# Hybrid transformer layer: gated delta-rule and causal attention heads, MLP, gated embedding

A Trainium2 kernel in Tile, and a series of changes to it. Each change is traced through the code, then its result is given.

The kernel normalises and transposes four 128-row blocks of x, then runs every projection as three float32r matmuls on high and low parts of both operands. Four delta-rule heads (`gdn_head`, `scan`, `finish`) and four causal softmax heads (`moba_head`) fill `mixT`, which feeds the output projection, a squared-ReLU MLP and a tanh-gated embedding. TensorE writes PSUM tiles from four tags, `mm`, `tr`, `lv` and `mo`, with two one-bank slots each; ScalarE and VectorE evacuate them into SBUF, and GpSimd does the `pow` steps. SBUF tiles share slots by tag, among them `qF` and `AT` with three, `u0` with four and `B` with sixteen. Semaphores are derived from tile accesses, and a tile waits for its slot until an earlier holder's last access has run.

## The inputs

The reference program's inputs, by name, type and shape:

~~~text
x: float32 [1, 512, 1024]
p: float32 [1, 1, 512, 256]
w_in: float32 [1, 1024, 3592]
conv_w: float32 [1, 4, 1536]
a_log: float32 [1, 4]
dt_bias: float32 [1, 4]
gdn_norm_w: float32 [1, 128]
w_out: float32 [1, 1024, 1024]
attn_pre_norm: float32 [1, 1024]
attn_post_norm: float32 [1, 1024]
mlp_pre_norm: float32 [1, 1024]
mlp_post_norm: float32 [1, 1024]
w_up: float32 [1, 1024, 4096]
w_down: float32 [1, 4096, 1024]
w_ple: float32 [1, 256, 1024]
w_ple_gate: float32 [1, 1024, 1024]
~~~

## The kernel

This version passes the check below.

~~~python
from contextlib import ExitStack
import numpy as np
import concourse.bass as bass
import concourse.tile as tile
from concourse import mybir
from concourse._compat import with_exitstack
F32 = mybir.dt.float32
F32R = mybir.dt.float32r
AF = mybir.ActivationFunctionType
ALU = mybir.AluOpType
AX = mybir.AxisListType.X
P = 128
T = 512
NT = T // P
D = 1024
KT = D // P
H = 4
DH = 128
FF = 4096
PLE = 256
EPS = 1e-6
ATT_SCALE = DH ** -0.5
C_Z = 1536
C_BA = 2048
C_MV = 2056
C_MQ = 2568
C_MK = 3080
BLK = 32
LVL = (32, 64)
K_ID = 0
K_TRI = 128
K_ONE = 256
K_LVL = 384
K_NEG = K_LVL + len(LVL) * 128
K_NGT = K_NEG + 128
K_END = K_NGT + 128
def constants():
    r = np.arange(P)
    c = np.zeros((P, K_END), np.float32)
    c[:, K_ID:K_ID + P] = np.eye(P)
    c[:, K_TRI:K_TRI + P] = r[:, None] <= r[None, :]
    c[:, K_ONE:K_ONE + P] = 1.0
    low = lambda s: (r[:, None] // (2 * s) == r[None, :] // (2 * s)) & (r[:, None] // s % 2 == 1) & (r[None, :] // s % 2 == 0)
    for i, s in enumerate(LVL):
        c[:, K_LVL + i * P:K_LVL + (i + 1) * P] = low(s)
    c[:, K_NEG:K_NEG + P] = np.where(r[None, :] > r[:, None], -3.0e38, 0.0)
    c[:, K_NGT:K_NGT + P] = np.where(r[None, :] < r[:, None], -3.0e38, 0.0)
    return c
def rope():
    inv = np.float32(500000.0) ** (-np.arange(16, dtype=np.float32) * np.float32(2.0 / 32))
    ang = np.arange(T, dtype=np.float32)[None, :] * inv[:, None].astype(np.float32)
    cos, sin = np.cos(ang), np.sin(ang)
    return np.concatenate([np.tile(np.concatenate([cos, cos]), (H, 1)), np.tile(np.concatenate([-sin, sin]), (H, 1))], 1)
@with_exitstack
def hybrid_layer(ctx: ExitStack, tc: tile.TileContext, x, p, w_in, w_out, w_up, w_down, w_ple, w_gate,
                 norms, small, consts, rot, out):
    nc = tc.nc
    PS = bass.MemoryType.PSUM
    cp = ctx.enter_context(tc.tile_pool(name="cp", bufs=1))
    wp = ctx.enter_context(tc.tile_pool(name="wp", bufs=1))
    act = ctx.enter_context(tc.tile_pool(name="act", bufs=1))
    ph2 = ExitStack()
    ps = ctx.enter_context(tc.tile_pool(name="ps", bufs=1, space=PS))
    def pmm(name):
        return ps.tile([P, 512], F32, tag="mm", bufs=2, name=name)
    def ptr(name):
        return ps.tile([P, 512], F32, tag="tr", bufs=2, name=name)
    def plv(name):
        return ps.tile([P, 512], F32, tag="lv", bufs=2, name=name)
    def pmo(name):
        return ps.tile([P, 512], F32, tag="mo", bufs=2, name=name)
    turn_no = [0]
    def pany(name):
        turn_no[0] += 1
        return (pmm, plv, pmo)[turn_no[0] % 3](name)
    def j4(ap):
        return ap.rearrange("p (j c) -> p j c", j=4)
    def bc(ap):
        return ap[:, None, :].to_broadcast([P, 4, ap.shape[-1]])
    def col(ap):
        return ap[:, :, None].to_broadcast([P, ap.shape[1], P])
    ph1 = ExitStack()
    e = ph1.enter_context(tc.tile_pool(name="e", bufs=1))
    kc = cp.tile([P, K_END], F32, name="kc")
    sm = cp.tile([P, 57], F32, name="sm")
    nw0 = e.tile([P, D], F32, name="nw0")
    x_h = [e.tile([P, D], F32, tag="x", bufs=4, name=f"x{t}") for t in range(NT)]
    load_x = lambda t: nc.sync.dma_start(x_h[t], x[t * P:(t + 1) * P, :])
    p_in = e.tile([P, NT, PLE], F32, name="p_in")
    nc.sync.dma_start(kc[:, K_ID:K_ID + P], consts[:, K_ID:K_ID + P])
    nc.sync.dma_start(p_in, p.rearrange("(t q) c -> q t c", q=P))
    warm = cp.tile([P, 1], F32, name="warm")
    nc.vector.memset(warm, 0.0)
    nc.scalar.activation(warm, warm, AF.Square)
    ident = kc[:, K_ID:K_ID + P]
    tri = kc[:, K_TRI:K_TRI + P]
    ones = kc[:, K_ONE:K_ONE + P]
    lvl = [kc[:, K_LVL + i * P:K_LVL + (i + 1) * P] for i in range(len(LVL))]
    neg = kc[:, K_NEG:K_NEG + P]
    ngt = kc[:, K_NGT:K_NGT + P]
    conv_w = sm[:, 0:48].rearrange("p (f i) -> p f i", i=4)
    gnorm = sm[:, 48:49]
    alog = sm[:, 49:53]
    dtb = sm[:, 53:57]
    half = cp.tile([P, 16], F32, name="half")
    nc.gpsimd.memset(half, -0.5)
    root = cp.tile([P, 4], F32, name="root")
    nc.gpsimd.memset(root, 0.5)
    def rsqrt(dst, ss, scale, n, eps=EPS):
        nc.gpsimd.tensor_scalar(dst, ss, scale, eps, op0=ALU.mult, op1=ALU.add)
        nc.gpsimd.tensor_tensor(dst, dst, half[:, :n], op=ALU.pow)
    more, loads = None, []
    def load_w(src, k0, nk, cols, name):
        n = nk * cols
        raw = wp.tile([P, 1040], F32, tag="raw", bufs=3, name=f"{name}_r")
        own = more and len(loads) % 8 > 3
        loads.append(name)
        hi = (more if own else wp).tile([P, 1040], F32R, tag="hi", bufs=4, name=f"{name}_h")
        lo = (more if own else wp).tile([P, 1040], F32R, tag="lo", bufs=4, name=f"{name}_l")
        nc.sync.dma_start(raw[:, :n].rearrange("p (k c) -> p k c", k=nk),
                          src[k0 * P:(k0 + nk) * P, :].rearrange("(k p) c -> p k c", p=P))
        nc.scalar.copy(hi[:, :n], raw[:, :n])
        nc.vector.tensor_sub(lo[:, :n], raw[:, :n], hi[:, :n].bitcast(F32))
        return (hi[:, :n].rearrange("p (k c) -> p k c", k=nk), lo[:, :n].rearrange("p (k c) -> p k c", k=nk))
    def load_chunk(src, cols, name, nk=KT):
        per = min(nk, 1024 // cols if cols <= 512 else 2)
        got = []
        for k0 in range(0, nk, per):
            hi, lo = load_w(src, k0, per, cols, f"{name}_{k0}")
            got += [(hi[:, i, :], lo[:, i, :]) for i in range(per)]
        return got
    def load_rows(src, name, order):
        got = {}
        for k0 in order:
            hi, lo = load_w(src, k0, 2, 512, f"{name}_{k0}")
            for i in range(2):
                got[k0 + i] = (hi[:, i, :], lo[:, i, :])
        return got
    def mm3(dst, l, r, start, stop, w_right=False):
        nc.tensor.matmul(dst, l[0], r[0], start=start, stop=False)
        ops = [(l[0], r[1]), (l[1], r[0])]
        for i, (a, b) in enumerate(ops[::-1] if w_right else ops):
            nc.tensor.matmul(dst, a, b, start=False, stop=stop and i == 1)
    def split_act(name, tag):
        return (act.tile([P, 512], F32R, tag=tag, bufs=16, name=f"{name}h"),
                act.tile([P, 512], F32R, tag=tag, bufs=16, name=f"{name}l"))
    def split_big(name):
        return (act.tile([P, KT, T], F32R, tag="Ah", bufs=1, name=f"{name}h"),
                act.tile([P, KT, T], F32R, tag="Al", bufs=1, name=f"{name}l"))
    def put_split(dst, src):
        nc.scalar.copy(dst[0], src)
        nc.vector.tensor_sub(dst[1], src, dst[0].bitcast(F32))
    def transpose_in(u, dst, t, name):
        for q in range(2):
            pt = ptr(f"{name}{t}_{q}")
            for i in range(4):
                k = 4 * q + i
                nc.tensor.transpose(pt[:, i * P:(i + 1) * P], u[:, k * P:(k + 1) * P], ident)
            s = (slice(None), slice(4 * q, 4 * q + 4), slice(t * P, (t + 1) * P))
            put_split((dst[0][s], dst[1][s]), j4(pt))
    uT = split_big("uT")
    dr = ctx.enter_context(tc.tile_pool(name="dr", bufs=1, space=bass.MemoryType.DRAM))
    hf = lambda i: slice(i * 512, (i + 1) * 512)
    wl = [load_chunk(w_ple[:, hf(i)], 512, f"wl{i}", nk=2) for i in range(2)]
    load_x(0)
    nc.sync.dma_start(nw0, norms[0:1, :].to_broadcast([P, D]))
    wv = []
    for t in range(NT):
        wv += load_chunk(w_in[t * 256:(t + 1) * 256, C_BA:C_BA + 520], 520, f"wv{t}", nk=2)
        if t == 0:
            load_x(1)
        if t == 1:
            load_x(2)
            load_x(3)
    nc.sync.dma_start(sm, small)
    nc.sync.dma_start(kc[:, P:], consts[:, P:])
    tk = lambda t: slice(t * P, (t + 1) * P)
    ple = dr.tile([2, T, 512], F32, name="ple")
    pT = [e.tile([P, 2, T], F32R, name=n) for n in ("pTh", "pTl")]
    for t in range(NT):
        pt = ptr(f"ppt{t}")
        for k in range(2):
            nc.tensor.transpose(pt[:, tk(k)], p_in[:, t, tk(k)], ident)
        put_split((pT[0][:, :, tk(t)], pT[1][:, :, tk(t)]), pt[:, 0:2 * P].rearrange("p (k c) -> p k c", k=2))
    def embed(i):
        for t in range(NT):
            pt = pany(f"pl{i}_{t}")
            for k in range(2):
                mm3(pt, (pT[0][:, k, tk(t)], pT[1][:, k, tk(t)]), wl[i][k], k == 0, k == 1, True)
            s = e.tile([P, 512], F32, tag="pl", bufs=8, name=f"pls{i}_{t}")
            (nc.vector.tensor_copy if t % 2 else nc.scalar.copy)(s, pt)
            nc.sync.dma_start(ple[i, tk(t), :], s)
    for t in range(NT):
        ss = e.tile([P, 1], F32, tag="s1", bufs=4, name=f"ss{t}")
        u = e.tile([P, D], F32, tag="u", bufs=2, name=f"u{t}")
        nc.scalar.activation(u, x_h[t], AF.Square, accum_out=ss)
        r = e.tile([P, 1], F32, tag="r1", bufs=4, name=f"r{t}")
        rsqrt(r, ss, 1.0 / D, 1)
        nc.vector.scalar_tensor_tensor(u, x_h[t], r, nw0, op0=ALU.mult, op1=ALU.mult)
        transpose_in(u, uT, t, "ut")
    for i in range(2):
        embed(i)
    ph1.close()
    g = ph2.enter_context(tc.tile_pool(name="g", bufs=1, reuse_waits="tile"))
    ba = g.tile([P, NT, 8], F32, name="ba")
    mov = g.tile([P, NT, 512], F32, name="mov")
    for t in range(NT):
        pts = []
        for a in (0, 260):
            pt = pany(f"wv{t}_{a}")
            for k in range(KT):
                mm3(pt[:, :260], (uT[0][:, k, tk(t)], uT[1][:, k, tk(t)]), (wv[k][0][:, a:a + 260], wv[k][1][:, a:a + 260]),
                    k == 0, k == KT - 1, True)
            pts.append(pt)
        nc.vector.tensor_copy(ba[:, t, :], pts[0][:, 0:8])
        nc.scalar.copy(mov[:, t, 0:252], pts[0][:, 8:260])
        nc.scalar.copy(mov[:, t, 252:512], pts[1][:, 0:260])
    n16 = lambda name: g.tile([P, H, NT], F32, name=name)
    beta, gg, e1, e2, zz, pp = (n16(n) for n in ("beta", "gg", "e1", "e2", "zz", "pp"))
    ba_t = ba.rearrange("p t c -> p c t")
    nc.scalar.activation(e1, ba_t[:, 0:4, :], AF.Exp, scale=-1.0)
    nc.vector.tensor_scalar_add(e1, e1, 1.0)
    nc.vector.reciprocal(beta, e1)
    dtb4 = dtb[:, :, None].to_broadcast([P, H, NT])
    nc.vector.tensor_add(gg, ba_t[:, 4:8, :], dtb4)
    nc.vector.scalar_tensor_tensor(e1, gg, -1.0, gg, op0=ALU.mult, op1=ALU.max)
    nc.scalar.activation(e1, e1, AF.Exp, scale=-1.0)
    nc.vector.tensor_scalar_add(e2, e1, 2.0)
    nc.vector.reciprocal(e2, e2)
    nc.vector.tensor_mul(e1, e1, e2)
    nc.vector.tensor_mul(zz, e1, e1)
    nc.vector.tensor_scalar(pp, zz, 1.0 / 17, None, op0=ALU.mult)
    for c in (15, 13, 11, 9, 7, 5, 3, 1):
        nc.vector.scalar_tensor_tensor(pp, pp, 1.0 / c, zz if c > 1 else e1, op0=ALU.add, op1=ALU.mult)
    nc.vector.tensor_scalar(gg, gg, 0.0, 0.5, op0=ALU.max, op1=ALU.mult)
    nc.vector.tensor_add(pp, pp, gg)
    ea = g.tile([P, H], F32, name="ea")
    nc.scalar.activation(ea, alog, AF.Exp)
    nc.vector.tensor_scalar_mul(ea, ea, -2.0)
    gpad = g.tile([P, P], F32, name="gpad")
    nc.gpsimd.memset(gpad, 0.0)
    nc.vector.tensor_mul(gpad[:, 0:16].rearrange("p (h t) -> p h t", h=H), pp, ea[:, :, None].to_broadcast([P, H, NT]))
    def proj_conv(c, h, y):
        f = c * 4 + h
        w = load_chunk(w_in[:, f * P:(f + 1) * P], P, f"w{c}{h}")
        pm = pmm(f"pc{c}{h}")
        for k in range(KT):
            mm3(pm, w[k], (uT[0][:, k, :], uT[1][:, k, :]), k == 0, k == KT - 1)
        nc.scalar.activation(y, pm, AF.Copy, scale=conv_w[:, f, 3:4])
        for i in (1, 2, 3):
            nc.vector.scalar_tensor_tensor(y[:, i:], pm[:, :T - i], conv_w[:, f, 3 - i:4 - i], y[:, i:],
                                           op0=ALU.mult, op1=ALU.add)
        th = g.tile([P, T], F32, tag="F", bufs=3, name=f"th{c}{h}")
        nc.scalar.activation(th, y, AF.Tanh, scale=0.5)
        nc.vector.scalar_tensor_tensor(y, th, 1.0, y, op0=ALU.add, op1=ALU.mult)
    def turned(src, name):
        pt = ptr(name)
        for j in range(4):
            nc.tensor.transpose(pt[:, tk(j)], src[:, tk(j)], ident)
        return pt
    def sumsq(src, dst, name):
        for j in range(4):
            jk = g.tile([P, P], F32, tag="junk", bufs=2, name=f"{name}{j}")
            nc.scalar.activation(jk, src[:, tk(j)], AF.Square, accum_out=dst[:, j:j + 1])
    small4 = lambda name: g.tile([P, 4], F32, name=name)
    XX = [g.tile([P, 16, P], F32, tag="X", bufs=2, name=n) for n in ("XT", "X")]
    for x_ in XX:
        nc.gpsimd.memset(x_, 0.0)
    scr = dr.tile([16, 4, BLK, BLK], F32, name="scr")
    scx = dr.tile([2, 16, 4, BLK, BLK], F32, name="scx")
    gc, gl, eg, dk, neg_eg = (g.tile([P, 16], F32, name=n) for n in ("gc", "gl", "eg", "dk", "neg_eg"))
    hs = lambda h: slice(4 * h, 4 * h + 4)
    E = []
    def decays():
        pg = plv("pgc")
        nc.tensor.matmul(pg[:, 0:P], tri, gpad, start=True, stop=True)
        nc.tensor.matmul(pg[:, P:2 * P], ones, gpad, start=True, stop=True)
        nc.vector.tensor_copy(gc, pg[:, 0:16])
        nc.vector.tensor_copy(gl, pg[:, P:P + 16])
        nc.vector.tensor_sub(dk, gl, gc)
        nc.scalar.activation(dk, dk, AF.Exp)
        nc.scalar.activation(eg, gc, AF.Exp)
        nc.scalar.activation(gl, gl, AF.Exp)
        nc.vector.tensor_scalar_mul(neg_eg, eg, -1.0)
        for h in range(H):
            pG = plv(f"pG{h}")
            for j in range(4):
                nc.tensor.transpose(pG[:, tk(j)], gc[:, 4 * h + j:4 * h + j + 1].to_broadcast([P, P]), ident)
            Eh = act.tile([P, 4, P], F32, tag="B", bufs=16, name=f"E{h}")
            for j in range(4):
                nc.vector.scalar_tensor_tensor(Eh[:, j, :], pG[:, tk(j)], gc[:, 4 * h + j:4 * h + j + 1], ngt,
                                               op0=ALU.subtract, op1=ALU.add)
            nc.scalar.activation(Eh, Eh, AF.Exp)
            E.append(Eh)
    kF, kd, NTt, rho, irt = [], [], [], [], []
    def key_head(h):
        kf = kF[h]
        pkk = plv(f"pkk{h}")
        for j in range(4):
            nc.tensor.matmul(pkk[:, tk(j)], kf[:, tk(j)], kf[:, tk(j)], start=True, stop=True)
        pk = turned(kf, f"ptk{h}")
        ss, rh, ir = (small4(f"{n}{h}") for n in ("ssk", "rho", "irt"))
        sumsq(pk, ss, f"jk{h}")
        nc.vector.tensor_scalar_add(ss, ss, 4 * EPS)
        nc.vector.reciprocal(rh, ss)
        nc.vector.tensor_mul(rh, rh, beta[:, h, :])
        nc.gpsimd.tensor_tensor(ir, ss, root, op=ALU.pow)
        nc.gpsimd.tensor_scalar(ir, ir, 0.5, None, op0=ALU.mult)
        rho.append(rh)
        irt.append(ir)
        nt = act.tile([P, 4, P], F32, tag="B", bufs=16, name=f"NT{h}")
        for j in range(4):
            nc.vector.scalar_tensor_tensor(nt[:, j, :], pkk[:, tk(j)], rh[:, j:j + 1], E[h][:, j, :],
                                           op0=ALU.mult, op1=ALU.mult)
        NTt.append(nt)
        for b in range(4):
            s = slice(b * BLK, (b + 1) * BLK)
            nc.sync.dma_start(scr[hs(h), b].rearrange("j r c -> r j c"), nt[s, :, s])
        kdh = g.tile([P, 4, P], F32, tag="kd", bufs=4, name=f"kd{h}")
        nc.vector.tensor_mul(kdh, j4(pk), col(dk[:, hs(h)]))
        kd.append(kdh)
    for h in range(H):
        kF.append(g.tile([P, T], F32, tag="kF", bufs=4, name=f"kF{h}"))
        proj_conv(1, h, kF[h])
        if h == 1:
            decays()
            key_head(0)
        if h:
            key_head(h)
    M = g.tile([64, 2, BLK, BLK], F32, tag="M", bufs=1, name="M")
    N_, V_ = M[:, 0], M[:, 1]
    flat = lambda ap: ap.rearrange("p r c -> p (r c)")
    nc.gpsimd.memset(flat(V_), 0.0)
    nc.gpsimd.memset(flat(V_)[:, ::BLK + 1], 1.0)
    nc.sync.dma_start(flat(N_), scr.rearrange("u b r c -> (u b) (r c)"))
    for k in range(BLK - 1):
        a, b = k + 1, BLK - 1 - k
        tm = g.tile([64, a, b], F32, tag="tm", bufs=2, name=f"tm{k}")
        nc.vector.tensor_mul(tm, V_[:, :a, k:k + 1].to_broadcast([64, a, b]), N_[:, k:k + 1, a:].to_broadcast([64, a, b]))
        nc.vector.tensor_sub(V_[:, :a, a:], V_[:, :a, a:], tm)
    nc.sync.dma_start(scx[0].rearrange("u b r c -> (u b) (r c)"), flat(V_))
    nc.scalar.copy(N_.rearrange("p r c -> p c r"), V_)
    nc.sync.dma_start(scx[1].rearrange("u b r c -> (u b) (r c)"), flat(N_))
    for i in (1, 0):
        for b in range(4):
            s = slice(b * BLK, (b + 1) * BLK)
            nc.sync.dma_start(XX[i][s, :, s], scx[i, :, b].rearrange("u r c -> r u c"))
    u0, qF, AT, rqs, mixT = [], [], [], [], {}
    def gdn_head(h):
        qf = g.tile([P, T], F32, tag="qF", bufs=3, name=f"qF{h}")
        proj_conv(0, h, qf)
        pkq = ptr(f"pkq{h}")
        for j in range(4):
            nc.tensor.matmul(pkq[:, tk(j)], kF[h][:, tk(j)], qf[:, tk(j)], start=True, stop=True)
        at = g.tile([P, 4, P], F32, tag="AT", bufs=3, name=f"AT{h}")
        nc.vector.tensor_mul(at, j4(pkq), E[h])
        pq = turned(qf, f"ptq{h}")
        ss, rq = small4(f"ssq{h}"), small4(f"rq{h}")
        sumsq(pq, ss, f"jq{h}")
        rsqrt(rq, ss, 1.0, 4, 4 * EPS)
        nc.gpsimd.tensor_scalar(rq, rq, ATT_SCALE, None, op0=ALU.mult)
        vf = g.tile([P, T], F32, tag="F", bufs=3, name=f"vF{h}")
        proj_conv(2, h, vf)
        pv = turned(vf, f"pv{h}")
        u = g.tile([P, 4, P], F32, tag="u0", bufs=4, name=f"u{h}")
        nc.vector.tensor_mul(u, j4(pv), col(irt[h]))
        u0.append(u)
        qF.append(qf)
        AT.append(at)
        rqs.append(rq)
    rope_t = g.tile([P, 2, T], F32, name="rope")
    nc.sync.dma_start(rope_t, rot.rearrange("q (i t) -> q i t", i=2))
    def proj_rot(c0, name):
        dst = [act.tile([P, T], F32, tag="B", bufs=16, name=f"{name}{h}") for h in range(H)]
        a, b = (g.tile([P, T], F32, tag="AT", bufs=3, name=f"{name}{n}") for n in ("ra", "rb"))
        for h in range(H):
            r = slice(32 * h, 32 * h + 32)
            w = load_chunk(w_in[:, c0 + h * P:c0 + (h + 1) * P], P, f"w{name}{h}")
            pm = pmm(f"p{name}{h}")
            for k in range(KT):
                mm3(pm, w[k], (uT[0][:, k, :], uT[1][:, k, :]), k == 0, k == KT - 1)
            nc.scalar.copy(dst[h], pm)
            nc.scalar.copy(a[r], pm[r])
            for i in range(2):
                nc.sync.dma_start(b[32 * h + 16 * i:32 * h + 16 * i + 16], a[32 * h + 16 - 16 * i:32 * h + 32 - 16 * i])
        nc.vector.tensor_mul(a, a, rope_t[:, 0])
        nc.vector.tensor_mul(b, b, rope_t[:, 1])
        nc.vector.tensor_add(b, a, b)
        for h in range(H):
            r = slice(32 * h, 32 * h + 32)
            nc.sync.dma_start(dst[h][r], b[r])
        return dst
    gdn_head(0)
    mok, moq = proj_rot(C_MK, "mk"), proj_rot(C_MQ, "mq")
    gdn_head(1)
    XT, X = XX
    left = lambda ap, n: ap.rearrange("p (a c) -> p a c", c=2 * n)[:, :, 0:n]
    h64 = lambda pt: pt[:, 0:256].rearrange("p (j c) -> p j c", c=64)
    for i, n in enumerate(LVL):
        for h in range(H):
            py = plv(f"py{i}{h}")
            for j in range(4):
                nc.tensor.matmul(h64(py)[:, j, :], NTt[h][:, j, :], left(X[:, 4 * h + j, :], n), start=True, stop=True)
            Y = g.tile([P, 4, 64], F32, tag="Y", bufs=2, name=f"Y{i}{h}")
            mask = left(lvl[i], n)[:, None, :, :].to_broadcast([P, 4, 64 // n, n])
            cut = lambda ap: ap.rearrange("p j (a c) -> p j a c", c=n)
            nc.vector.tensor_mul(cut(Y), cut(h64(py)), mask)
            pw = plv(f"pw{i}{h}")
            if n < 64:
                for j in range(4):
                    nc.tensor.matmul(h64(pw)[:, j, :], XT[:, 4 * h + j, :], Y[:, j, :], start=True, stop=True)
                xl = X[:, hs(h), :].rearrange("p j (a c) -> p j a c", c=2 * n)[:, :, :, 0:n]
                nc.vector.tensor_sub(xl, xl, cut(h64(pw)))
                px = plv(f"px{i}{h}")
                for j in range(4):
                    nc.tensor.transpose(px[:, tk(j)], X[:, 4 * h + j, :], ident)
                nc.scalar.copy(XT[:, hs(h), :], j4(px))
            else:
                pw_ = h64(pw)[0:64]
                for j in range(4):
                    nc.tensor.matmul(pw_[:, j, :], Y[:, j, :], XT[:, 4 * h + j, 64:], start=True, stop=True)
                nc.vector.tensor_sub(XT[0:64, hs(h), 64:], XT[0:64, hs(h), 64:], pw_)
    def scan(heads):
        S = {}
        for j in range(4):
            vn, o = {}, {h: u0[h][:, j, :] for h in heads}
            at4 = lambda h: slice(4 * h + j, 4 * h + j + 1)
            one = lambda pt, h, i: pt[:, (2 * (h % 2) + i) * P:(2 * (h % 2) + i + 1) * P]
            if j:
                p1 = plv(f"ks{j}{heads[0]}")
                for h in heads:
                    nc.tensor.matmul(one(p1, h, 0), kF[h][:, tk(j)], S[h], start=True, stop=True)
                    nc.tensor.matmul(one(p1, h, 1), qF[h][:, tk(j)], S[h], start=True, stop=True)
                    nc.vector.scalar_tensor_tensor(o[h], one(p1, h, 0), neg_eg[:, at4(h)], o[h], op0=ALU.mult, op1=ALU.add)
            p2 = plv(f"vn{j}{heads[0]}")
            for h in heads:
                nc.tensor.matmul(one(p2, h, 0), XT[:, 4 * h + j, :], o[h], start=True, stop=True)
                vn[h] = g.tile([P, P], F32, tag="vn", bufs=4, name=f"vn{j}{h}_s")
                nc.scalar.activation(vn[h], one(p2, h, 0), AF.Copy, scale=rho[h][:, j:j + 1])
                if j:
                    nc.scalar.activation(o[h], one(p1, h, 1), AF.Copy, scale=eg[:, at4(h)])
            p3 = plv(f"po{j}{heads[0]}")
            for h in heads:
                if j < 3:
                    nc.tensor.matmul(one(p3, h, 1), kd[h][:, j, :], vn[h], start=True, stop=True)
                nc.tensor.matmul(one(p3, h, 0), AT[h][:, j, :], vn[h], start=True, stop=True)
                if j < 3:
                    S2 = g.tile([P, P], F32, tag="S", bufs=4, name=f"S{j}{h}")
                    if j:
                        nc.vector.scalar_tensor_tensor(S2, S[h], gl[:, at4(h)], one(p3, h, 1), op0=ALU.mult, op1=ALU.add)
                    else:
                        nc.vector.tensor_copy(S2, one(p3, h, 1))
                    S[h] = S2
                if j:
                    nc.vector.tensor_add(o[h], one(p3, h, 0), o[h])
                else:
                    nc.scalar.copy(o[h], one(p3, h, 0))
    def finish(h):
        s, u, rq = small4(f"so{h}"), u0[h], rqs[h]
        sumsq(u.rearrange("p j c -> p (j c)"), s, f"jo{h}")
        nc.vector.tensor_mul(s, s, rq)
        nc.vector.tensor_mul(s, s, rq)
        rsqrt(s, s, 1.0 / DH, 4)
        nc.vector.scalar_tensor_tensor(s, s, 0.5, rq, op0=ALU.mult, op1=ALU.mult)
        for j in range(4):
            nc.scalar.activation(u[:, j, :], u[:, j, :], AF.Copy, scale=s[:, j:j + 1])
    def moba_head(h):
        PT = g.tile([P, 4, T], F32, tag="M", bufs=1, name=f"PT{h}")
        for i in range(4):
            N = (i + 1) * P
            sc = pmo(f"sc{h}_{i}")
            nc.tensor.matmul(sc[:, :N], moq[h][:, tk(i)], mok[h][:, :N], start=True, stop=True)
            nc.vector.tensor_add(sc[:, tk(i)], sc[:, tk(i)], neg)
            mx = g.tile([P, 1], F32, tag="mx", bufs=3, name=f"mx{h}_{i}")
            nc.vector.reduce_max(mx, sc[:, :N], axis=AX)
            nc.vector.tensor_scalar_mul(mx, mx, -ATT_SCALE)
            pr = g.tile([P, T], F32, tag="pr", bufs=2, name=f"pr{h}_{i}")
            sum_ = g.tile([P, 1], F32, tag="sum", bufs=3, name=f"sum{h}_{i}")
            nc.scalar.activation(pr[:, :N], sc[:, :N], AF.Exp, bias=mx, scale=ATT_SCALE, accum_out=sum_)
            nc.vector.reciprocal(sum_, sum_)
            nc.vector.tensor_scalar(pr[:, :N], pr[:, :N], sum_, None, op0=ALU.mult)
            pt = pmo(f"prt{h}_{i}")
            for j in range(i + 1):
                nc.tensor.transpose(pt[:, tk(j)], pr[:, tk(j)], ident)
            nc.scalar.copy(PT[:, 0:i + 1, tk(i)], pt[:, :N].rearrange("p (j c) -> p j c", c=P))
        po = pmo(f"pav{h}")
        for j in range(4):
            nc.tensor.matmul(po[:, j * P:], mov[:, j, tk(h)], PT[:, j, j * P:], start=j == 0, stop=j == 3)
        mixT[4 + h] = split_act(f"mx{h}", "B")
        put_split(mixT[4 + h], po)
    scan((0, 1))
    moba_head(0)
    gdn_head(2)
    moba_head(1)
    gdn_head(3)
    moba_head(2)
    scan((2, 3))
    finish(0)
    finish(1)
    moba_head(3)
    finish(2)
    finish(3)
    for h in range(H):
        w = load_chunk(w_in[:, C_Z + h * P:C_Z + (h + 1) * P], P, f"wz{h}")
        pz = pmm(f"pz{h}")
        for k in range(KT):
            mm3(pz, w[k], (uT[0][:, k, :], uT[1][:, k, :]), k == 0, k == KT - 1)
        z = g.tile([P, T], F32, tag="qF", bufs=3, name=f"z{h}")
        nc.scalar.activation(z, pz, AF.Tanh, scale=0.5)
        nc.vector.scalar_tensor_tensor(z, z, 1.0, pz, op0=ALU.add, op1=ALU.mult)
        pt = turned(u0[h].rearrange("p j c -> p (j c)"), f"pot{h}")
        nc.vector.scalar_tensor_tensor(z, pt, gnorm, z, op0=ALU.mult, op1=ALU.mult)
        m = split_act(f"mg{h}", "B")
        nc.scalar.copy(m[0], z)
        nc.vector.tensor_sub(m[1], z, m[0].bitcast(F32))
        mixT[h] = m
    ph2.close()
    m_ = ctx.enter_context(tc.tile_pool(name="m", bufs=1, reuse_waits="tile"))
    more = ctx.enter_context(tc.tile_pool(name="wp2", bufs=1, reuse_waits="tile"))
    loads.clear()
    nw = []
    for i in (1, 2):
        w_t = m_.tile([P, D], F32, tag="nw", bufs=2, name=f"nw{i}")
        nc.sync.dma_start(w_t, norms[i:i + 1, :].to_broadcast([P, D]))
        nw.append(w_t)
    h_t = [m_.tile([P, D], F32, name=f"h{t}") for t in range(NT)]
    def sum_half(src, dst, name):
        jk = m_.tile([P, 512], F32, tag="njk", bufs=2, name=f"{name}j")
        nc.scalar.activation(jk, src, AF.Square, accum_out=dst)
    def ss_tile(name):
        return m_.tile([P, 2], F32, tag="ns", bufs=10, name=f"{name}s")
    def norm_r(ss, name):
        r = m_.tile([P, 1], F32, tag="nr", bufs=3, name=f"{name}r")
        nc.gpsimd.tensor_add(r, ss[:, 0:1], ss[:, 1:2])
        rsqrt(r, r, 1.0 / D, 1)
        return r
    u2T = split_big("u2T")
    wo = load_rows(w_out[:, hf(0)], "wo0", (4, 6, 0, 2))
    ks = (4, 5, 6, 7, 0, 1, 2, 3)
    def out_proj(pt, t, k):
        mm3(pt, (mixT[k][0][:, tk(t)], mixT[k][1][:, tk(t)]), wo[k], k == ks[0], k == ks[-1])
    po_ss = [ss_tile(f"pn{t}") for t in range(NT)]
    pts = [pany(f"po0{t}") for t in range(NT)]
    for k in ks:
        for t in range(NT):
            out_proj(pts[t], t, k)
    for t in range(NT):
        pt = pts[t]
        nc.vector.tensor_copy(h_t[t][:, hf(0)], pt)
        sum_half(pt, po_ss[t][:, 0:1], f"pn0{t}")
    wo = load_rows(w_out[:, hf(1)], "wo1", (4, 6, 0, 2))
    xrs, r2s = [], []
    EARLY = 4
    w_b = {}
    def load_up(b):
        w_b[b] = load_chunk(w_up[:, tk(b)], P, f"wu{b}")
    for b in range(EARLY):
        load_up(b)
    for t in range(NT):
        xr = m_.tile([P, D], F32, tag="acc", bufs=4, name=f"xr{t}")
        nc.sync.dma_start(xr, x[tk(t), :])
        pt = pany(f"po1{t}")
        for k in ks:
            out_proj(pt, t, k)
            if t > 1 and k == ks[1]:
                transpose_in(xrs[t - 2], u2T, t - 2, "u2")
        sum_half(pt, po_ss[t][:, 1:2], f"pn1{t}")
        r = norm_r(po_ss[t], f"pn{t}")
        ss = ss_tile(f"mn{t}")
        for i, src in enumerate((h_t[t][:, hf(0)], pt)):
            hh = h_t[t][:, hf(i)]
            nc.vector.scalar_tensor_tensor(hh, src, r, nw[0][:, hf(i)], op0=ALU.mult, op1=ALU.mult)
            nc.vector.tensor_add(hh, hh, xr[:, hf(i)])
        for i in range(2):
            hh = h_t[t][:, hf(i)]
            nc.vector.tensor_mul(xr[:, hf(i)], hh, nw[1][:, hf(i)])
            sum_half(hh, ss[:, i:i + 1], f"mn{i}{t}")
        xrs.append(xr)
        r2 = m_.tile([P, 1], F32, tag="r2", bufs=4, name=f"r2_{t}")
        nc.gpsimd.tensor_add(r2, ss[:, 0:1], ss[:, 1:2])
        nc.gpsimd.tensor_scalar(r2, r2, 1.0 / D, EPS, op0=ALU.mult, op1=ALU.add)
        nc.vector.reciprocal(r2, r2)
        r2s.append(r2)
    NG = 4
    f_b = {}
    def up(b, c0, c1):
        if b not in w_b:
            load_up(b)
        if b not in f_b:
            f_b[b] = split_act(f"f{b}", "B")
        w, ft = w_b[b], f_b[b]
        pt = pany(f"pu{b}_{c0}")
        n = c1 - c0
        for k in range(KT):
            mm3(pt[:, :n], w[k], (u2T[0][:, k, c0:c1], u2T[1][:, k, c0:c1]), k == 0, k == KT - 1)
        a = m_.tile([P, 512], F32, tag="ra", bufs=3, name=f"a{b}_{c0}")
        nc.scalar.activation(a[:, :n], pt[:, :n], AF.Relu)
        nc.scalar.activation(ft[0][:, c0:c1], a[:, :n], AF.Square)
        nc.vector.tensor_mul(a[:, :n], a[:, :n], a[:, :n])
        nc.vector.tensor_sub(ft[1][:, c0:c1], a[:, :n], ft[0][:, c0:c1].bitcast(F32))
    for b in range(EARLY):
        up(b, 0, T // 2)
        if b in (0, 2):
            transpose_in(xrs[2 + b // 2], u2T, 2 + b // 2, "u2")
    for b in range(EARLY):
        up(b, T // 2, T)
    acc = [m_.tile([P, D], F32, tag="acc", bufs=4, name=f"acc{t}") for t in range(NT)]
    def finish(t):
        r = norm_r(po_ss[t], f"qn{t}")
        for i in range(2):
            a, hh = acc[t][:, hf(i)], h_t[t][:, hf(i)]
            nc.vector.scalar_tensor_tensor(a, a, r, nw[2][:, hf(i)], op0=ALU.mult, op1=ALU.mult)
            nc.vector.tensor_add(hh, hh, a)
    for gi in range(NG):
        for b in range(8 * gi, 8 * gi + 8):
            if b >= EARLY:
                up(b, 0, T)
        f = [f_b[8 * gi + k] for k in range(8)]
        if gi == NG - 1:
            h2T = split_big("h2T")
            nw.append(m_.tile([P, D], F32, tag="nw", bufs=2, name="nw3"))
            nc.sync.dma_start(nw[2], norms[3:4, :].to_broadcast([P, D]))
        for i in range(2):
            w = load_chunk(w_down[gi * D:(gi + 1) * D, hf(i)], 512, f"wd{gi}_{i}")
            pts = [pany(f"pd{gi}_{i}_{t}") for t in range(NT)]
            def down(t, k):
                mm3(pts[t], (f[k][0][:, tk(t)], f[k][1][:, tk(t)]), w[k], k == 0, k == 7)
            def evac(t):
                if gi == 0:
                    nc.scalar.mul(acc[t][:, hf(i)], pts[t], r2s[t])
                else:
                    a = acc[t][:, hf(i)]
                    nc.vector.scalar_tensor_tensor(a, pts[t], r2s[t], a, op0=ALU.mult, op1=ALU.add)
            if gi < NG - 1:
                for k in range(8):
                    for t in range(NT):
                        down(t, k)
                for t in range(NT):
                    evac(t)
                continue
            for t in range(NT):
                for k in range(8):
                    down(t, k)
                evac(t)
                if i == 0:
                    po_ss[t] = ss_tile(f"qn{t}")
                sum_half(acc[t][:, hf(i)], po_ss[t][:, i:i + 1], f"qn{i}{t}")
                if i == 1:
                    finish(t)
                    if t:
                        transpose_in(h_t[t - 1], h2T, t - 1, "h2")
    for i in range(2):
        wg = load_chunk(w_gate[:, hf(i)], 512, f"wg{i}")
        for t in range(NT):
            for c0, c1 in ((0, 512),) if (i, t) != (1, NT - 1) else ((0, 256), (256, 512)):
                n = c1 - c0
                cs = slice(i * 512 + c0, i * 512 + c1)
                pl = m_.tile([P, 512], F32, tag="pl", bufs=3, name=f"ple{i}_{t}_{c0}")
                nc.sync.dma_start(pl[:, :n], ple[i, tk(t), c0:c1])
                pt = pany(f"pg{i}_{t}_{c0}")
                for k in range(KT):
                    mm3(pt[:, :n], (h2T[0][:, k, tk(t)], h2T[1][:, k, tk(t)]), (wg[k][0][:, c0:c1], wg[k][1][:, c0:c1]),
                        k == 0, k == KT - 1)
                s = m_.tile([P, 512], F32, tag="ra", bufs=3, name=f"sg{i}_{t}_{c0}")
                nc.scalar.activation(s[:, :n], pt[:, :n], AF.Tanh, scale=0.5)
                nc.vector.scalar_tensor_tensor(s[:, :n], s[:, :n], 1.0, pl[:, :n], op0=ALU.add, op1=ALU.mult)
                nc.vector.scalar_tensor_tensor(s[:, :n], s[:, :n], 0.5, h_t[t][:, cs], op0=ALU.mult, op1=ALU.add)
                nc.sync.dma_start(out[tk(t), cs], s[:, :n])
            if (i, t) == (0, 1):
                transpose_in(h_t[-1], h2T, NT - 1, "h2")
_INS = ["x", "p", "w_in", "w_out", "w_up", "w_down", "w_ple", "w_ple_gate"]
def kernel(**inputs):
    import concourse.bacc as bacc
    from concourse.bass_utils import run_bass_kernel_spmd
    nc = bacc.Bacc("TRN2", target_bir_lowering=False, num_devices=1)
    a = {k: np.asarray(v) for k, v in inputs.items()}
    arrays = {}
    for name in _INS:
        v = a[name]
        arrays[name] = np.ascontiguousarray(v.reshape(v.shape[-2:]))
    col = np.arange(128).reshape(4, 32)
    swap = lambda h: [h if i == 0 else 0 if i == h else i for i in range(4)]
    head = np.concatenate([128 * h + col[swap(h)].ravel() for h in range(H)])
    order = np.concatenate([np.arange(C_MV), 3080 + np.arange(512), 2056 + head, 2568 + head])
    arrays["w_in"] = np.ascontiguousarray(arrays["w_in"][:, order])
    arrays["norms"] = np.concatenate([a[k] for k in ("attn_pre_norm", "attn_post_norm", "mlp_pre_norm", "mlp_post_norm")], 0)
    conv = a["conv_w"][0].reshape(4, 12, P).transpose(2, 1, 0).reshape(P, 48)
    wide = lambda v: np.broadcast_to(v.reshape(1, -1), (P, v.size))
    arrays["small"] = np.ascontiguousarray(np.concatenate(
        [conv, a["gdn_norm_w"].reshape(P, 1), wide(a["a_log"]), wide(a["dt_bias"])], 1))
    arrays["consts"] = constants()
    arrays["rope"] = rope()
    args = [nc.dram_tensor(f"in_{n}", v.shape, mybir.dt.from_np(v.dtype), kind="ExternalInput").ap() for n, v in arrays.items()]
    args.append(nc.dram_tensor("out", (T, D), F32, kind="ExternalOutput").ap())
    with tile.TileContext(nc) as tc:
        hybrid_layer(tc, *args)
    r = run_bass_kernel_spmd(nc, [{f"in_{n}": v for n, v in arrays.items()}], core_ids=[0])
    return r.results[0]["out"].reshape(1, T, D)
~~~

## The check

Each version is built for the chip and then run in the instruction-level simulator with its race detector on. The run must end, and the outputs must be finite and agree with the reference within bounds. A version can fail by a data race (a PSUM bank conflict among them), a semaphore race, a deadlock, NaN or inf, wrong values, a read of memory that it has not written, or a refusal by the build. The simulator fills memory that was never written with NaN and refuses most reads of bytes that still belong to an earlier tile. Tile gives a tile its slot at its first write; tiles of one tag take their slots in the order in which the code first writes them, while other ready work may be reordered; a deadlock over slots is found when the kernel is built.

## Change 1, to the kernel above

~~~diff
--- before.py
+++ after.py
@@ -420,6 +420,29 @@
                 for j in range(4):
                     nc.tensor.matmul(pw_[:, j, :], Y[:, j, :], XT[:, 4 * h + j, 64:], start=True, stop=True)
                 nc.vector.tensor_sub(XT[0:64, hs(h), 64:], XT[0:64, hs(h), 64:], pw_)
+    u0, qF, AT, rqs, mixT = [], [], [], [], {}
+    def gdn_head(h):
+        qf = g.tile([P, T], F32, tag="qF", bufs=3, name=f"qF{h}")
+        proj_conv(0, h, qf)
+        pkq = ptr(f"pkq{h}")
+        for j in range(4):
+            nc.tensor.matmul(pkq[:, tk(j)], kF[h][:, tk(j)], qf[:, tk(j)], start=True, stop=True)
+        at = g.tile([P, 4, P], F32, tag="AT", bufs=3, name=f"AT{h}")
+        nc.vector.tensor_mul(at, j4(pkq), E[h])
+        pq = turned(qf, f"ptq{h}")
+        ss, rq = small4(f"ssq{h}"), small4(f"rq{h}")
+        sumsq(pq, ss, f"jq{h}")
+        rsqrt(rq, ss, 1.0, 4, 4 * EPS)
+        nc.gpsimd.tensor_scalar(rq, rq, ATT_SCALE, None, op0=ALU.mult)
+        vf = g.tile([P, T], F32, tag="F", bufs=3, name=f"vF{h}")
+        proj_conv(2, h, vf)
+        pv = turned(vf, f"pv{h}")
+        u = g.tile([P, 4, P], F32, tag="u0", bufs=4, name=f"u{h}")
+        nc.vector.tensor_mul(u, j4(pv), col(irt[h]))
+        u0.append(u)
+        qF.append(qf)
+        AT.append(at)
+        rqs.append(rq)
     def scan(heads):
         S = {}
         for j in range(4):
@@ -488,18 +511,14 @@
             nc.tensor.matmul(po[:, j * P:], mov[:, j, tk(h)], PT[:, j, j * P:], start=j == 0, stop=j == 3)
         mixT[4 + h] = split_act(f"mx{h}", "B")
         put_split(mixT[4 + h], po)
-    scan((0, 1))
-    moba_head(0)
-    gdn_head(2)
-    moba_head(1)
-    gdn_head(3)
-    moba_head(2)
-    scan((2, 3))
-    finish(0)
-    finish(1)
-    moba_head(3)
-    finish(2)
-    finish(3)
+    for h in (0, 2):
+        gdn_head(h)
+        gdn_head(h + 1)
+        scan((h, h + 1))
+        moba_head(h)
+        moba_head(h + 1)
+        finish(h)
+        finish(h + 1)
     for h in range(H):
         w = load_chunk(w_in[:, C_Z + h * P:C_Z + (h + 1) * P], P, f"wz{h}")
         pz = pmm(f"pz{h}")
~~~

The change adds a second definition of `gdn_head` with fresh `u0`, `qF`, `AT`, `rqs` and `mixT` after the level merge, and replaces the interleaved tail with a loop over head pairs. Two things are to be checked: whether `scan`, `finish` and the `z` loop index the lists at the intended heads, and whether every `gdn_head` call, early ones included, can get its `qF`, `AT` and `u0` slots.

The early `gdn_head(0)` and `gdn_head(1)` use the first definition and append to the first lists. The second `u0, qF, AT, rqs, mixT = [], [], [], [], {}` then binds all five names to empty objects before `scan`, `finish`, `moba_head` and the `z` loop read them. The loop calls `gdn_head` for heads 0, 1, 2, 3 and each call appends one entry, so index h is head h. Two entries stand when the first `scan((h, h + 1))` is traced and four at the second.

After the rebinding an early `qf` is last read by `turned(qf, f"ptq{h}")`, and an early `at` or `u` has only its `tensor_mul` write. Their slots return without any scan.

In the loop, heads 0 and 1 hold two of three `qF` and two of three `AT` slots until `j` = 3 of their scan. Head 2 takes the third, and head 3 takes one that this scan, written earlier, gives back. The four `u` tiles live until `turned` in the `z` loop, and tag `u0` has four slots.

Verdict: it passes the check.

Result: the version passed the check.

## Change 2, on top of change 1

~~~diff
--- before.py
+++ after.py
@@ -390,9 +390,7 @@
             r = slice(32 * h, 32 * h + 32)
             nc.sync.dma_start(dst[h][r], b[r])
         return dst
-    gdn_head(0)
     mok, moq = proj_rot(C_MK, "mk"), proj_rot(C_MQ, "mq")
-    gdn_head(1)
     XT, X = XX
     left = lambda ap, n: ap.rearrange("p (a c) -> p a c", c=2 * n)[:, :, 0:n]
     h64 = lambda pt: pt[:, 0:256].rearrange("p (j c) -> p j c", c=64)
@@ -446,38 +444,38 @@
     def scan(heads):
         S = {}
         for j in range(4):
-            vn, o = {}, {h: u0[h][:, j, :] for h in heads}
+            p1, p2, p3, vn = {}, {}, {}, {}
             at4 = lambda h: slice(4 * h + j, 4 * h + j + 1)
-            one = lambda pt, h, i: pt[:, (2 * (h % 2) + i) * P:(2 * (h % 2) + i + 1) * P]
+            o = {h: u0[h][:, j, :] for h in heads}
             if j:
-                p1 = plv(f"ks{j}{heads[0]}")
                 for h in heads:
-                    nc.tensor.matmul(one(p1, h, 0), kF[h][:, tk(j)], S[h], start=True, stop=True)
-                    nc.tensor.matmul(one(p1, h, 1), qF[h][:, tk(j)], S[h], start=True, stop=True)
-                    nc.vector.scalar_tensor_tensor(o[h], one(p1, h, 0), neg_eg[:, at4(h)], o[h], op0=ALU.mult, op1=ALU.add)
-            p2 = plv(f"vn{j}{heads[0]}")
+                    p1[h] = plv(f"ks{j}{h}")
+                    nc.tensor.matmul(p1[h][:, 0:P], kF[h][:, tk(j)], S[h], start=True, stop=True)
+                    nc.tensor.matmul(p1[h][:, P:2 * P], qF[h][:, tk(j)], S[h], start=True, stop=True)
+                    nc.vector.scalar_tensor_tensor(o[h], p1[h][:, 0:P], neg_eg[:, at4(h)], o[h], op0=ALU.mult, op1=ALU.add)
             for h in heads:
-                nc.tensor.matmul(one(p2, h, 0), XT[:, 4 * h + j, :], o[h], start=True, stop=True)
+                p2[h] = ptr(f"vn{j}{h}")
+                nc.tensor.matmul(p2[h][:, 0:P], XT[:, 4 * h + j, :], o[h], start=True, stop=True)
                 vn[h] = g.tile([P, P], F32, tag="vn", bufs=4, name=f"vn{j}{h}_s")
-                nc.scalar.activation(vn[h], one(p2, h, 0), AF.Copy, scale=rho[h][:, j:j + 1])
+                nc.scalar.activation(vn[h], p2[h][:, 0:P], AF.Copy, scale=rho[h][:, j:j + 1])
                 if j:
-                    nc.scalar.activation(o[h], one(p1, h, 1), AF.Copy, scale=eg[:, at4(h)])
-            p3 = plv(f"po{j}{heads[0]}")
+                    nc.scalar.activation(o[h], p1[h][:, P:2 * P], AF.Copy, scale=eg[:, at4(h)])
             for h in heads:
+                p3[h] = plv(f"po{j}{h}")
                 if j < 3:
-                    nc.tensor.matmul(one(p3, h, 1), kd[h][:, j, :], vn[h], start=True, stop=True)
-                nc.tensor.matmul(one(p3, h, 0), AT[h][:, j, :], vn[h], start=True, stop=True)
+                    nc.tensor.matmul(p3[h][:, P:2 * P], kd[h][:, j, :], vn[h], start=True, stop=True)
+                nc.tensor.matmul(p3[h][:, 0:P], AT[h][:, j, :], vn[h], start=True, stop=True)
                 if j < 3:
                     S2 = g.tile([P, P], F32, tag="S", bufs=4, name=f"S{j}{h}")
                     if j:
-                        nc.vector.scalar_tensor_tensor(S2, S[h], gl[:, at4(h)], one(p3, h, 1), op0=ALU.mult, op1=ALU.add)
+                        nc.vector.scalar_tensor_tensor(S2, S[h], gl[:, at4(h)], p3[h][:, P:2 * P], op0=ALU.mult, op1=ALU.add)
                     else:
-                        nc.vector.tensor_copy(S2, one(p3, h, 1))
+                        nc.vector.tensor_copy(S2, p3[h][:, P:2 * P])
                     S[h] = S2
                 if j:
-                    nc.vector.tensor_add(o[h], one(p3, h, 0), o[h])
+                    nc.vector.tensor_add(o[h], p3[h][:, 0:P], o[h])
                 else:
-                    nc.scalar.copy(o[h], one(p3, h, 0))
+                    nc.scalar.copy(o[h], p3[h][:, 0:P])
     def finish(h):
         s, u, rq = small4(f"so{h}"), u0[h], rqs[h]
         sumsq(u.rearrange("p j c -> p (j c)"), s, f"jo{h}")
~~~

The change removes the early `gdn_head(0)` and `gdn_head(1)` calls and gives each head in `scan` its own PSUM tiles, `p1` and `p3` from `plv` and `p2` from `ptr`. Two things are to be checked: whether the two slots each of `lv` and `tr` free up in the order `scan` needs them, and whether all four heads' lists are filled before `scan` and `finish` read them.

For `j` above 0 the first head loop takes `p1[h] = plv(f"ks{j}{h}")` twice, which fills both `lv` slots. The next loop takes `p2[h] = ptr(f"vn{j}{h}")`, two tiles for the two `tr` slots, so it asks nothing of `lv`; `gdn_head` drains its own `tr` tiles, and those of heads 2 and 3 come behind the first scan's in the tag. The activation into `vn[h]` drains `p2[h]`, and the activation into `o[h]` makes the last read of `p1[h]`. Both lines stand before `p3[h] = plv(f"po{j}{h}")`, so `p3` finds its two slots.

`p3[h]` is drained into `S2` and `o[h]` before the next `j` asks for `p1`. Two matmuls share each `p1` bank with `start=True`; by the PSUM page of the Trainium skill this clears written-bits, not data, so columns 0 to 127 stay readable.

The lists rebound after the level merge start empty. The loop runs `gdn_head(h)` and `gdn_head(h + 1)` ahead of `scan((h, h + 1))`, giving entries 0 and 1, then 2 and 3. `finish(h)` reads `u0[h]` and `rqs[h]` later in the same pass, so every index exists and names its own head.

Verdict: it passes the check.

Result: the version passed the check.

## Change 3, to the kernel above

~~~diff
--- before.py
+++ after.py
@@ -488,18 +488,14 @@
             nc.tensor.matmul(po[:, j * P:], mov[:, j, tk(h)], PT[:, j, j * P:], start=j == 0, stop=j == 3)
         mixT[4 + h] = split_act(f"mx{h}", "B")
         put_split(mixT[4 + h], po)
-    scan((0, 1))
-    moba_head(0)
-    gdn_head(2)
-    moba_head(1)
-    gdn_head(3)
-    moba_head(2)
-    scan((2, 3))
-    finish(0)
-    finish(1)
-    moba_head(3)
-    finish(2)
-    finish(3)
+    for h in (0, 2):
+        gdn_head(h)
+        gdn_head(h + 1)
+        scan((h, h + 1))
+        moba_head(h)
+        moba_head(h + 1)
+        finish(h)
+        finish(h + 1)
     for h in range(H):
         w = load_chunk(w_in[:, C_Z + h * P:C_Z + (h + 1) * P], P, f"wz{h}")
         pz = pmm(f"pz{h}")
~~~

The change replaces the interleaved sequence of `scan`, `moba_head`, `gdn_head` and `finish` calls with a loop that handles heads in pairs, each pair starting with two `gdn_head` calls. Two things are to be checked: whether `u0[h]`, `qF[h]`, `AT[h]` and `rqs[h]` hold head `h` wherever they are read, and whether the `qF`, `AT` and `u0` slots suffice for all tiles live at once.

The early `gdn_head(0)` and `gdn_head(1)` fill entries 0 and 1 of the lists. The loop's own calls for heads 0 and 1 append entries 2 and 3, and those for heads 2 and 3 append entries 4 and 5. `scan((h, h + 1))` with h = 2 therefore pairs `kF[2]` with a second head-0 tile, which gives wrong values. The build meets another fault before any value exists.

`qF` and `AT` hold the early pair plus one tile. The first scan reads only early tiles, so it can run and free them. Tag `u0` has four slots: entries 0 to 3 fill them, and the `z` loop reads each of these through `turned(u0[h].rearrange("p j c -> p (j c)"), f"pot{h}")`. Head 2's new `u` must wait for the first such transpose.

That transpose needs a `tr` slot, of which there are two. `pv` of head 2 keeps one until `nc.vector.tensor_mul(u, j4(pv), col(irt[h]))` writes the waiting `u`; `pv` of head 3 keeps the other for the same reason. `u` waits for `pot0`, `pot0` waits for `pv`, and `pv` waits for `u`.

Verdict: it deadlocks.

Result: the version deadlocked.

~~~text
DeadlockException: Deadlock detected!
Tile u2_2306 (needed by I-2307, InstTensorTensor from kernel.py::366) is waiting for a slot of tag 'u0' of pool 'g' (bufs=4); all of that tag's slots are held by u0_1159, u0_1813, u1_1575, u1_1923.
Tile pot0_2725 (needed by I-2726, InstMatmult from kernel.py::259) is waiting for a slot of tag 'tr' of pool 'ps' (bufs=2); all of that tag's slots are held by pv2_2301, pv3_2411.
Tile z3_2854 (needed by I-2855, InstActivation from kernel.py::505) is waiting for a slot of tag 'qF' of pool 'g' (bufs=3); all of that tag's slots are held by z0_2722, z1_2766, z2_2810.
Tile wo1_2_r_3042 (needed by I-3045, InstDMACopy from kernel.py::120) is waiting for a slot of tag 'raw' of pool 'wp' (bufs=3); all of that tag's slots are held by wo1_0_r_3036, wo1_4_r_3024, wo1_6_r_3030.
[cut]
~~~

## Change 4, on top of change 2

~~~diff
--- before.py
+++ after.py
@@ -345,29 +345,6 @@
         for b in range(4):
             s = slice(b * BLK, (b + 1) * BLK)
             nc.sync.dma_start(XX[i][s, :, s], scx[i, :, b].rearrange("u r c -> r u c"))
-    u0, qF, AT, rqs, mixT = [], [], [], [], {}
-    def gdn_head(h):
-        qf = g.tile([P, T], F32, tag="qF", bufs=3, name=f"qF{h}")
-        proj_conv(0, h, qf)
-        pkq = ptr(f"pkq{h}")
-        for j in range(4):
-            nc.tensor.matmul(pkq[:, tk(j)], kF[h][:, tk(j)], qf[:, tk(j)], start=True, stop=True)
-        at = g.tile([P, 4, P], F32, tag="AT", bufs=3, name=f"AT{h}")
-        nc.vector.tensor_mul(at, j4(pkq), E[h])
-        pq = turned(qf, f"ptq{h}")
-        ss, rq = small4(f"ssq{h}"), small4(f"rq{h}")
-        sumsq(pq, ss, f"jq{h}")
-        rsqrt(rq, ss, 1.0, 4, 4 * EPS)
-        nc.gpsimd.tensor_scalar(rq, rq, ATT_SCALE, None, op0=ALU.mult)
-        vf = g.tile([P, T], F32, tag="F", bufs=3, name=f"vF{h}")
-        proj_conv(2, h, vf)
-        pv = turned(vf, f"pv{h}")
-        u = g.tile([P, 4, P], F32, tag="u0", bufs=4, name=f"u{h}")
-        nc.vector.tensor_mul(u, j4(pv), col(irt[h]))
-        u0.append(u)
-        qF.append(qf)
-        AT.append(at)
-        rqs.append(rq)
     rope_t = g.tile([P, 2, T], F32, name="rope")
     nc.sync.dma_start(rope_t, rot.rearrange("q (i t) -> q i t", i=2))
     def proj_rot(c0, name):
@@ -454,7 +431,7 @@
                     nc.tensor.matmul(p1[h][:, P:2 * P], qF[h][:, tk(j)], S[h], start=True, stop=True)
                     nc.vector.scalar_tensor_tensor(o[h], p1[h][:, 0:P], neg_eg[:, at4(h)], o[h], op0=ALU.mult, op1=ALU.add)
             for h in heads:
-                p2[h] = ptr(f"vn{j}{h}")
+                p2[h] = plv(f"vn{j}{h}")
                 nc.tensor.matmul(p2[h][:, 0:P], XT[:, 4 * h + j, :], o[h], start=True, stop=True)
                 vn[h] = g.tile([P, P], F32, tag="vn", bufs=4, name=f"vn{j}{h}_s")
                 nc.scalar.activation(vn[h], p2[h][:, 0:P], AF.Copy, scale=rho[h][:, j:j + 1])
~~~

The change deletes the `gdn_head` definition and lists before `rope_t`, and in `scan` takes `p2` from `plv` instead of `ptr`. Two things are to be checked: whether every use of `gdn_head` and its lists follows a remaining definition, and whether `p2[h]` can get one of the two `lv` slots given when `p1[h]` of both heads is last read.

In the version it starts from, the only calls of `gdn_head` stand in the pair loop, after the level merge. The definition and the five names that stay are placed between the merge and `def scan(heads)`, so every call and every read of `u0`, `qF`, `AT`, `rqs` and `mixT` finds a name bound earlier.

Tag `lv` has two slots. At `j` = 0 the `p1` loop is skipped, and `p2` and `p3` pass through the tag in turn. At `j` = 1 `p1[0]` and `p1[1]` are first written before any `p2`, and they take both slots. `p2[h] = plv(f"vn{j}{h}")` for head 0, tile `vn10`, then asks for a third.

The last read of `p1[h]` is `nc.scalar.activation(o[h], p1[h][:, P:2 * P], AF.Copy, scale=eg[:, at4(h)])`. It overwrites `o[h]`, the operand that the `p2[h]` matmul reads, so it must follow that matmul for either head. `p2[0]` waits for a slot of `p1[0]` or `p1[1]`; `p1[0]` waits for the `p2[0]` matmul, and `p1[1]` for that of `p2[1]`, which is behind `p2[0]` in the tag. Two held, none free: the circle is closed.

Verdict: it deadlocks.

Result: the version deadlocked.

~~~text
DeadlockException: Deadlock detected!
Tile vn10_1733 (needed by I-1734, InstMatmult from kernel.py::435) is waiting for a slot of tag 'lv' of pool 'ps' (bufs=2); all of that tag's slots are held by ks10_1725, ks11_1729.
Tile qF3_2099 (needed by I-2131, InstActivation from kernel.py::249) is waiting for a slot of tag 'qF' of pool 'g' (bufs=3); all of that tag's slots are held by qF0_1485, qF1_1595, qF2_1989.
Tile wo0_4_h_2687 (needed by I-2690, InstTensorCopy from kernel.py::122) is waiting for a slot of tag 'hi' of pool 'wp' (bufs=4); all of that tag's slots are held by wz0_0_h_2494, wz1_0_h_2538, wz2_0_h_2582, wz3_0_h_2626.
Tile pz0_2499 (needed by I-2500, InstMatmult from kernel.py::140) is waiting for a slot of tag 'mm' of pool 'ps' (bufs=2); all of that tag's slots are held by pc03_2106, pc23_2170.
[cut]
~~~
